# A change to a kernel

A Trainium2 kernel in raw Bass. Each change is traced through the code before it is run; then its result is given, and at the end why.

## The inputs

From the reference program:

~~~python
D_MODEL = 1024
BATCH = 1
SEQ = 512
DEPTH = 2
N_MIXERS = 2
N_MLA = (DEPTH + 1) // 2
N_HGRN = DEPTH // 2
MLA_HEADS = 8
MLA_Q_LORA = 512
MLA_KV_LORA = 256
MLA_NOPE = 128
MLA_ROPE = 64
MLA_V = 128
ROPE_BASE = 10000.0
ATTN_BLOCK = 128
HGRN_HEADS = 8
HGRN_DK = D_MODEL // HGRN_HEADS
HGRN_DV = D_MODEL // HGRN_HEADS
HGRN_CHUNK = 32
D_FF = 4 * D_MODEL
EPS = 1e-6
DEPTH_2 = 1
HEAD_DIM = 64
DSA_HEADS = 16
DSA_KV_DIM = 64
IDX_HEADS = 8
IDX_DIM = 32
DSA_TOPK = 256
NSA_HEADS = 16
NSA_KV_HEADS = 2
NSA_GROUP = NSA_HEADS // NSA_KV_HEADS
CMP_BLOCK = 32
CMP_STRIDE = 16
SEL_BLOCK = 64
SEL_TOPN = 4
WINDOW = 512
SSD_INNER = 2 * D_MODEL
SSD_HEAD_DIM = 64
SSD_HEADS = SSD_INNER // SSD_HEAD_DIM
SSD_GROUPS = 4
SSD_HPG = SSD_HEADS // SSD_GROUPS
SSD_STATE = 128
SSD_CONV_DIM = SSD_INNER + 2 * SSD_GROUPS * SSD_STATE
CONV_WIDTH = 4
SSD_CHUNK = 128
D_FF_2 = 4 * D_MODEL
Q_BLOCK = 128
NEG = -1e30
D_IN = sum(IN_SPLITS)
_drawn_inputs = setup_inputs
def setup_inputs(seed=0):
    out = dict(first_inputs(seed))
    for name, value in second_inputs(seed + 1).items():
        if name != "x":
            out[name + "_2"] = value
    return out
def setup_inputs(seed=0):
    import zlib
    import numpy as np
    out = dict(_drawn_inputs(seed))
    spreads = {}
    factors = {'hgrn_lb_logits': 8.0,
     'norm1_g_2': 6.174,
     'dsa_q_norm_2': 8.0,
     'dsa_k_norm_2': 8.0,
     'nsa_q_norm_2': 8.0,
     'nsa_k_norm_2': 8.0,
     'nsa_cmp_pos_2': 8.0,
     'ssd_conv_b_2': 8.0,
     'ssd_d_2': 8.0,
     'ssd_norm_g_2': 8.0,
     'norm2_g_2': 4.874}
    for name, (base, spread) in spreads.items():
        noise = np.random.default_rng([zlib.crc32(name.encode()), seed]).standard_normal(out[name].shape)
        drawn = base * np.exp(spread * noise) if base else spread * noise
        out[name] = jnp.asarray(drawn.astype(out[name].dtype))
    for name, factor in factors.items():
        out[name] = (out[name] * factor).astype(out[name].dtype)
    return out
~~~

## The kernel

This version passes the check below. Parts that the changes do not touch are left out, as marked.

~~~python
from contextlib import ExitStack
import numpy as np
import concourse.bass as bass
from concourse import mybir
P = 128
F32 = mybir.dt.float32
F32R = mybir.dt.float32r
I32 = mybir.dt.int32
ALU = mybir.AluOpType
ACT = mybir.ActivationFunctionType
AX_X = mybir.AxisListType.X
T = 512
D = 1024
NT = D // P
QT = T // P
RING = 4
BLK = 8
# ... lines 18 to 29 left out
GRPS, HPG = 4, 8
# ... lines 31 to 33 left out
PT_LEN = [T - P * k for k in range(QT)]
CAUSAL_AT = [0, 128, 384, 768]
COUNTS = [
    ("mla_in", 7), ("mla_rope", 2), ("mla_heads", 8), ("mla_o", 8),
    ("mlp0_up0", 16), ("mlp0_down0", 16), ("mlp0_up1", 16), ("mlp0_down1", 16),
    ("hgrn_heads", 32), ("hgrn_o", 8),
# ... lines 40 to 46 stand in the diff
N_BLOCKS = 0
for _name, _n in COUNTS:
    FIRST[_name] = N_BLOCKS
    N_BLOCKS += _n
SPLITS = [(0, FIRST["mla_rope"]), (FIRST["mla_o"], FIRST["nsa_cmp"]), (FIRST["dsa_out"], N_BLOCKS)]
def is_split(b):
# ... lines 53 to 57 left out
for _name, _n in [
    ("gains", 64), ("q_norm", 4), ("kv_norm", 2), ("lb", 16), ("o_norm", 1),
    ("norm1", 8), ("dsa_q", 1), ("dsa_k", 1), ("nsa_q", 1), ("nsa_k", 3), ("cmp_pos", 64),
    ("conv_w", 96), ("conv_b", 24), ("dt_bias", 1), ("a_log", 1), ("ssd_d", 16), ("ssd_norm", 16),
# ... lines 62 to 76 left out
    def put(name, v):
        v = np.asarray(v, np.float32).reshape(v.shape[0], -1)
        t[:v.shape[0], TABS[name]:TABS[name] + v.shape[1]] = v
# ... lines 80 to 114 left out
class Memory:
# ... lines 116 to 125 left out
        self.ssum = sb("ssum", T)
        self.root = sb("root", 96)
        self.inv = sb("inv", 96)
# ... lines 129 to 136 left out
        self.a_hi = at("a_hi", 0, NT, T, dt=F32R)
        self.hid_hi = at("hid_hi", 4096, 16, T, dt=F32R)
        self.hid_lo = at("hid_lo", 12288, 16, T, dt=F32R)
# ... lines 140 to 147 left out
        self.a2_lo = at("a2_lo", 35328, NT, T, dt=F32R)
        tiles = lambda x: x.rearrange("p s (b t) -> p (s b) t", t=T)
        self.in_hi, self.in_lo = tiles(self.ring_hi), tiles(self.ring_lo)
        self.ps = ctx.enter_context(nc.psum_tensor("ps", [P, 8 * T], F32))
    def sem(self, name):
        if name not in self.sem_of:
            self.sem_of[name] = self.new_sem(name)
        return self.sem_of[name]
    def past(self, name, kind):
        names = list(NORMS)
        return sum(NORMS[n][KINDS.index(kind)] for n in names[:names.index(name)])
    def norm_bank(self, name):
        return self.bank(6 if name.startswith("norm_") else 7)
    def bank(self, b, rows=slice(0, P)):
        return self.ps[rows, b * T:(b + 1) * T]
    def t(self, name, n, rows=slice(0, P), at=0):
        return self.tab[rows, TABS[name] + at:TABS[name] + at + n]
    def c(self, name, k=0, rows=slice(0, P)):
        return self.col[rows, COLS[name] + k:COLS[name] + k + 1]
# ... lines 167 to 175 left out
def stream_weights(sp, M, wall, blocks, behind_first):
# ... lines 177 to 179 left out
    def load(b, i=None):
# ... lines 181 to 183 left out
        else:
            sp.wait_ge(M.sem("blocks_used"), step + (b - RING + 1))
# ... lines 186 to 202 left out
def round_block(act, M, b, i=None, step=0, fresh=False):
    hi, _, slots = split_slot(M, b)
    wait_block(act, M, b, i, step)
    if not fresh:
        act.wait_ge(M.sem("blocks_used"), (0 if i is None else i * step) + (b - slots + 1))
    act.activation(hi, M.ring[:, b % RING, :], ACT.Copy).then_inc(M.sem("blocks_rounded"), 1)
def rest_block(dve, M, b, i=None, step=0):
    hi, lo, _ = split_slot(M, b)
    dve.wait_ge(M.sem("blocks_rounded"), (0 if i is None else i * step) + (splits_before(b) + 1))
    dve.tensor_tensor(lo, M.ring[:, b % RING, :], hi.bitcast(F32), ALU.subtract).then_inc(M.sem("blocks_split"), 1)
def wait_split(pe, M, b, i=None, step=0):
    count = splits_before(b) + 1
    pe.wait_ge(M.sem("blocks_split"), count if i is None else i * step + count)
def block_tile(M, b, j):
    return M.ring[:, b % RING, j * P:(j + 1) * P]
def wait_block(pe, M, b, i=None, step=0):
    need = 16 * (b // RING + 1)
    pe.wait_ge(M.sem(f"weights_in{b % RING}"), need if i is None else i * (16 * step // RING) + need)
def gemm_pe(pe, M, name, tiles, per_tile, rhs, unroll, banks=4, looped=True, first_wait=None):
    used, free = M.sem("blocks_used"), M.sem(f"{name}_free")
    def tile(i, u):
        pe.wait_ge(free, u + 1 if i is None else i * unroll + (u + 1))
        for blk in range(per_tile):
            b = FIRST[name] + u * per_tile + blk
            wait_block(pe, M, b, i, unroll * per_tile)
            for k in range(BLK):
                kk = blk * BLK + k
                if first_wait and u == 0:
                    first_wait(kk)
                mm = pe.matmul(M.bank(u % banks), block_tile(M, b, k), rhs(kk),
                               start=(kk == 0), stop=(kk == per_tile * BLK - 1))
            mm.then_inc(used, 1)
# ... lines 235 to 241 left out
def split_matmul(pe, M, out, b, k, hi, lo, start, stop):
    w_hi, w_lo = [x[:, k * P:(k + 1) * P] for x in split_slot(M, b)[:2]]
    pe.matmul(out, w_hi, hi, start=start, stop=False)
    pe.matmul(out, w_hi, lo, start=False, stop=False)
    return pe.matmul(out, w_lo, hi, start=False, stop=stop)
def gemm_split_pe(pe, M, name, tiles, per_tile, hi, lo, unroll, banks=4, first_wait=None, looped=True, base=0,
                  done=0, between={}):
    used, free = M.sem("blocks_used"), M.sem(f"{name}_free")
    def tile(i, u, wait=None):
        pe.wait_ge(free, u + 1 if i is None else i * unroll + (u + 1))
        for blk in range(per_tile):
            b = FIRST[name] + u * per_tile + blk
            wait_split(pe, M, b, i, unroll * per_tile)
            for k in range(BLK):
                kk = blk * BLK + k
                if wait:
                    wait(kk)
# ... lines 259 to 262 left out
            mm.then_inc(used, 1)
# ... lines 264 to 271 left out
def gemm_out(eng, M, name, tiles, per_tile, unroll, banks, move, looped=True, given=False, ahead=None):
    used, free = M.sem("blocks_used"), M.sem(f"{name}_free")
    if not given:
        eng.drain().then_inc(free, banks)
    def tile(i, u):
        first = FIRST[name] + u * per_tile
        done = first + per_tile
        for blk in range(per_tile - 1):
            if ahead:
                ahead(first + blk, i, unroll * per_tile)
        eng.wait_ge(used, done if i is None else i * (unroll * per_tile) + done)
        move(u if i is None else i * unroll + u, u).then_inc(free, 1)
# ... lines 284 to 294 left out
def norm_act_root(act, M, name, dim):
    act.wait_ge(M.sem("norm_total"), 1 + M.past(name, "total"))
    act.activation(M.root[:, 0:QT], M.norm_bank(name)[:, 0:QT], ACT.Sqrt, bias=M.eps, scale=1.0 / dim)\
       .then_inc(M.sem("norm_root"), 1)
def norm_total_pe(pe, M, bank, src, first=True, last=True):
    for c in range(QT):
        mm = pe.matmul(bank[:, c:c + 1], src[:, c * P:(c + 1) * P], M.t("ones", 1),
                       start=(first and c == 0), stop=last, skip_group_check=True)
    return mm
def norm_spread_pe(pe, M, bank, columns):
    for c in range(QT):
        mm = pe.matmul(bank[:, c * P:(c + 1) * P], columns(c), M.t("ident", P), start=True, stop=True)
    return mm
def norm_pe(pe, M, name, n):
    pe.wait_ge(M.sem("norm_summed"), n + M.past(name, "summed"))
    norm_total_pe(pe, M, M.norm_bank(name), M.ssum).then_inc(M.sem("norm_total"), 1)
    norm_root_pe(pe, M, name)
def norm_root_pe(pe, M, name):
    pe.wait_ge(M.sem("norm_inverse"), 1 + M.past(name, "inverse"))
    norm_spread_pe(pe, M, M.norm_bank(name), lambda c: M.inv[:, c:c + 1].broadcast_to([P, P]))\
        .then_inc(M.sem("norm_spread"), 1)
def norm_dve_root(dve, M, name):
    dve.wait_ge(M.sem("norm_root"), 1 + M.past(name, "root"))
    dve.reciprocal(M.inv[:, 0:QT], M.root[:, 0:QT]).then_inc(M.sem("norm_inverse"), 1)
    dve.wait_ge(M.sem("norm_spread"), 1 + M.past(name, "spread"))
def scale_dve(dve, M, name, src, dst, gain, n):
    for k in range(n):
        dve.scalar_tensor_tensor(out=dst(k), in0=src(k), scalar=gain(k), in1=M.norm_bank(name),
                                 op0=ALU.mult, op1=ALU.mult).then_inc(M.sem("norm_scaled"), 1)
# ... lines 324 to 353 left out
def att_divide_dve(dve, M, A, V, n, base, gate=None):
# ... lines 355 to 377 left out
def att_out_pe(pe, M, A, V, n, base, values, bank, rows=slice(0, P)):
    pe.wait_ge(M.sem(f"{A}_kept"), base + (n + 1))
    for k in range(QT):
        mm = pe.matmul(M.ps[rows, bank * T + k * P:(bank + 1) * T], values(k),
                       V.pt[:, PT_AT[k]:PT_AT[k] + PT_LEN[k]], start=(k == 0), stop=(k == QT - 1))
# ... lines 383 to 387 left out
        self.top, self.ntop, self.sum, self.inv = [
            rest[:, 1408 + 8 * n:1416 + 8 * n].rearrange("p (a b) -> p a b", b=QT) for n in range(4)]
# ... lines 390 to 393 left out
def to_m_act(act, M, name, per_tile, unroll, banks, ahead=None):
    squared, summed = M.sem("norm_squared"), M.sem("norm_summed")
    def move(t, u):
        act.wait_ge(summed, t + (1 + M.past(name, "summed")))
        act.activation(M.sq[:, u % 2, :], M.bank(u % banks), ACT.Square).then_inc(squared, 1)
        return act.activation(tile_at(M.m, t), M.bank(u % banks), ACT.Copy)
    gemm_out(act, M, name, NT, per_tile, unroll, banks, move, looped=False, ahead=ahead)
    norm_act_root(act, M, name, D)
def to_m_dve(dve, M, name, ahead=None):
    squared, summed = M.sem("norm_squared"), M.sem("norm_summed")
    dve.memset(M.ssum[:, :], 0.0)
    dve.drain().then_inc(summed, 2)
    for t in range(NT):
        dve.wait_ge(squared, t + 1 + M.past(name, "squared"))
        dve.tensor_tensor(M.ssum[:, :], M.ssum[:, :], M.sq[:, t % 2, :], ALU.add)
        dve.drain().then_inc(summed, 1)
# ... lines 410 to 422 left out
        self.angle, self.turns, self.rest = b[:, 24, :], b[:, 25, :], b[:, 26, :]
        self.scale = b[:, 23, :]
# ... lines 425 to 481 left out
def mla_in_pe(pe, M, between):
    for t in range(7):
# ... lines 484 to 486 left out
        for k in range(BLK):
            if t == 0:
                wait_scaled(pe, M, "norm_0")(k)
# ... lines 490 to 492 left out
        mm.then_inc(M.sem("blocks_used"), 1)
def mla_pe(pe, M, R):
    def total(name, n):
        pe.wait_ge(M.sem("norm_summed"), n + M.past(name, "summed"))
        norm_total_pe(pe, M, M.norm_bank(name), M.ssum).then_inc(M.sem("norm_total"), 1)
# ... lines 498 to 502 left out
    pe.wait_ge(M.sem("norm_scaled"), 4 + M.past("q_lora", "scaled"))
    pe.wait_ge(M.sem("mla_in_free"), 6)
    for pair in range(4):
# ... lines 506 to 511 left out
        mm.then_inc(M.sem("blocks_used" if pair % 2 else "rope_pairs"), 1)
# ... lines 513 to 516 left out
    pe.wait_ge(M.sem("norm_scaled"), 2 + M.past("kv_lora", "scaled"))
    pe.wait_ge(M.sem("mla_in_free"), 7)
    def head(h):
# ... lines 520 to 531 left out
        mm.then_inc(M.sem("blocks_used"), 1)
# ... lines 533 to 554 left out
def mla_act(act, M, R):
# ... lines 556 to 558 left out
    high = lambda k: act.activation(M.a_hi[:, k, :], M.h[:, k, :], ACT.Copy, scale=gain(k))\
        .then_inc(M.sem("tile_rounded"), 1)
    high(0)
    round_block(act, M, 0, fresh=True)
    for k in range(1, NT):
        high(k)
    round_block(act, M, 1, fresh=True)
    for k in range(NT):
        if k >= 2:
            act.wait_ge(M.sem("norm_summed"), k - 1 + M.past("norm_0", "summed"))
# ... lines 569 to 575 left out
    def square(name, n, first, dim):
        for k in range(n):
            act.wait_ge(M.sem("mla_in_free"), first + k + 1)
            if k >= 2:
                act.wait_ge(M.sem("norm_summed"), k - 1 + M.past(name, "summed"))
# ... lines 581 to 587 left out
    for pair in range(4):
        if pair % 2:
            act.wait_ge(M.sem("blocks_used"), FIRST["mla_rope"] + pair // 2 + 1)
# ... lines 591 to 595 left out
    def head(h):
        act.wait_ge(M.sem("blocks_used"), FIRST["mla_heads"] + h + 1)
# ... lines 598 to 603 left out
    for h in range(MLA_H):
# ... lines 605 to 610 left out
        act.activation(M.a_hi[:, h, :], M.bank(6), ACT.Copy).then_inc(M.sem("mla_y_high"), 1)
# ... lines 612 to 615 left out
def mla_dve(dve, M, R):
    gain = lambda k: M.c("gains", k)
    low = lambda k: deferred_low_dve(dve, M, "norm_0", k, gain)
    rest = lambda b: rest_block(dve, M, b)
# ... lines 620 to 633 left out
    dve.wait_ge(M.sem("norm_root"), 1 + M.past("norm_0", "root"))
    dve.reciprocal(M.inv[:, 0:QT], M.root[:, 0:QT]).then_inc(M.sem("norm_inverse"), 1)
    rest(5)
    dve.wait_ge(M.sem("norm_spread"), 1 + M.past("norm_0", "spread"))
    dve.tensor_copy(R.scale, M.norm_bank("norm_0"))
    dve.drain()
    def project(t):
        dve.wait_ge(M.sem("blocks_used"), t + 1)
# ... lines 642 to 645 left out
    def scale(name, first, n):
        scale_dve(dve, M, name, lambda k: R.proj[:, first + k, :], lambda k: R.proj[:, first + k, :],
                  lambda k: M.c("q_norm" if name == "q_lora" else "kv_norm", k), n)
# ... lines 649 to 671 left out
    norm_dve_root(dve, M, "kv_lora")
    scale("kv_lora", 4, 2)
# ... lines 674 to 677 left out
    def low_y(h):
        dve.wait_ge(M.sem("mla_y_high"), h + 1)
        dve.tensor_tensor(M.a_lo[:, h, :], M.bank(6), M.a_hi[:, h, :].bitcast(F32), ALU.subtract)\
           .then_inc(M.sem("mla_y"), 1)
    att_mask_dve(dve, M, "mla", R.att, 0, 0, mask, MLA_SCALE)
    for h in range(MLA_H):
# ... lines 684 to 688 left out
        for j in MLA_O_AT.get(h, ()):
            rest(FIRST["mla_o"] + j)
    low_y(MLA_H - 1)
    to_m_dve(dve, M, "mla_o", rest_ahead(dve, M))
    add_norm_deferred_dve(dve, M, "mla_o", lambda k: M.c("gains", 8 + k), "norm_1", lambda k: M.c("gains", 16 + k))
# ... lines 694 to 700 stand in the diff
def scaled_before(name):
    names = list(SPLIT_NORMS)
    return sum(SPLIT_NORMS[n] for n in names[:names.index(name)] if n not in DEFERRED)
def deferred_tile_act(act, M, norm, k, gain):
    act.activation(M.a_hi[:, k, :], M.h[:, k, :], ACT.Copy, scale=gain(k)).then_inc(M.sem("tile_rounded"), 1)
    if k >= 2:
        act.wait_ge(M.sem("norm_summed"), k - 1 + M.past(norm, "summed"))
    act.activation(M.sq[:, k % 2, :], M.h[:, k, :], ACT.Square).then_inc(M.sem("norm_squared"), 1)
def deferred_low_dve(dve, M, norm, k, gain):
    dve.wait_ge(M.sem("tile_rounded"), k + 1 + split_before(norm))
    dve.scalar_tensor_tensor(out=M.a_lo[:, k, :], in0=M.h[:, k, :], scalar=gain(k),
                             in1=M.a_hi[:, k, :].bitcast(F32), op0=ALU.mult, op1=ALU.subtract)\
       .then_inc(M.sem("norm_scaled"), 1)
def deferred_sum_dve(dve, M, norm, k):
    dve.wait_ge(M.sem("norm_squared"), k + 1 + M.past(norm, "squared"))
    if k == 0:
        dve.tensor_copy(M.ssum[:, :], M.sq[:, 0, :])
    else:
        dve.tensor_tensor(M.ssum[:, :], M.ssum[:, :], M.sq[:, k % 2, :], ALU.add)
    dve.drain().then_inc(M.sem("norm_summed"), 1)
def add_norm_deferred_dve(dve, M, branch, gain_m, norm, gain):
# ... lines 722 to 731 left out
def norm_total_once_pe(pe, M, norm):
    pe.wait_ge(M.sem("norm_summed"), NT + M.past(norm, "summed"))
    norm_total_pe(pe, M, M.norm_bank(norm), M.ssum).then_inc(M.sem("norm_total"), 1)
def split_norm_dve(dve, M, name, src, gain, hi, lo, before=None):
    def scale(k):
        if before:
            before(k)
        dve.scalar_tensor_tensor(out=M.sq[:, k % 2, :], in0=src(k), scalar=gain(k), in1=M.norm_bank(name),
                                 op0=ALU.mult, op1=ALU.mult).then_inc(M.sem("tile_scaled"), 1)
    n = SPLIT_NORMS[name]
    scale(0)
    for k in range(n):
        if k + 1 < n:
            dve.drain()
            scale(k + 1)
        dve.wait_ge(M.sem("tile_rounded"), k + 1 + split_before(name))
        dve.tensor_tensor(lo(k), M.sq[:, k % 2, :], hi(k).bitcast(F32), ALU.subtract)\
           .then_inc(M.sem("norm_scaled"), 1)
def split_norm_act(act, M, name, hi):
    for k in range(SPLIT_NORMS[name]):
        act.wait_ge(M.sem("tile_scaled"), k + 1 + scaled_before(name))
        act.activation(hi(k), M.sq[:, k % 2, :], ACT.Copy).then_inc(M.sem("tile_rounded"), 1)
    act.wait_ge(M.sem("norm_scaled"), SPLIT_NORMS[name] + M.past(name, "scaled"))
def split_input_dve(dve, M, name, gain, lo, before=None):
# ... lines 756 to 758 left out
def split_dve(dve, src, hi, lo):
    dve.tensor_copy(hi, src)
    dve.drain()
    dve.tensor_tensor(lo, src, hi.bitcast(F32), ALU.subtract)
    return dve.drain()
def first_tiles_pe(pe, M, name, norm, a_lo):
    for k in range(NT):
        wait_scaled(pe, M, norm)(k)
        for u in range(4):
# ... lines 768 to 772 left out
            if k == NT - 1:
                mm.then_inc(M.sem("blocks_used"), 1)
def mlp_pe(pe, M, name, norm, a_lo):
    total = lambda: norm_total_once_pe(pe, M, norm)
    spread = lambda: norm_root_pe(pe, M, norm)
# ... lines 778 to 795 left out
def hidden_act(act, M, name, part, root=None):
    used, free, ahead = M.sem("blocks_used"), M.sem(f"{name}_up{part}_free"), round_ahead(act, M)
    def tile(i, u):
        t = u if i is None else i * 4 + u
        act.wait_ge(used, t + (FIRST[f"{name}_up{part}"] + 1))
        act.wait_ge(M.sem(f"{name}_hidden"), t + (HALF * part + 1))
        act.activation(M.sq[:, u % 2, :], M.bank(u % 4), ACT.Relu).then_inc(free, 1)
# ... lines 803 to 810 left out
def hidden_dve(dve, M, name, part, norm, root=False):
    first = FIRST[f"{name}_up{part}"]
    def tile(i, u):
# ... lines 814 to 819 left out
        split_dve(dve, M.ssum[:, :], tile_at(M.hid_hi, t), tile_at(M.hid_lo, t)).then_inc(M.sem(f"{name}_hidden"), 1)
    if part == 0:
        dve.drain().then_inc(M.sem(f"{name}_hidden"), 2)
        rest_block(dve, M, first + RING)
        dve.wait_ge(M.sem("norm_root"), 1 + M.past(norm, "root"))
        dve.reciprocal(M.inv[:, 0:QT], M.root[:, 0:QT]).then_inc(M.sem("norm_inverse"), 1)
        rest_block(dve, M, first + 1 + RING)
        dve.wait_ge(M.sem("norm_spread"), 1 + M.past(norm, "spread"))
# ... lines 828 to 833 left out
    else:
        dve.wait_ge(M.sem("blocks_used"), first)
# ... lines 836 to 842 left out
def mlp_input_act(act, M, name, norm, branch, gain):
    act.drain().then_inc(M.sem(f"{name}_up0_free"), 4)
    for k in range(NT):
        act.wait_ge(M.sem("norm_added"), k + 1 + M.past(branch, "added"))
# ... lines 847 to 874 left out
def mlp_dve(dve, M, name, gain, norm):
# ... lines 876 to 884 left out
    def add(i, u):
        at = lambda n, per: n if i is None else i * per + n
        dve.wait_ge(M.sem("blocks_used"), at(FIRST[down] + 2 * (u + 1), 4))
# ... lines 888 to 891 left out
        dve.drain().then_inc(M.sem("norm_summed"), 1)
# ... lines 893 to 915 left out
        self.y_lo, self.y_hi = M.hid_lo[:, 0:8, :], M.hid_lo[:, 8:16, :]
# ... lines 917 to 949 left out
def hgrn_pe(pe, M, R):
    used = M.sem("blocks_used")
    readers = ["hg_banks_free", "hg_banks_free", "hg_v", "hg_gate_free"]
    def project(j, i, ahead, between=None):
# ... lines 954 to 963 left out
        mm.then_inc(used, 1)
# ... lines 965 to 975 left out
    def total(i):
        pe.wait_ge(M.sem("hg_squared"), i + 1)
        norm_total_pe(pe, M, M.bank(7), M.sq[:, 0, :]).then_inc(M.sem("hg_total"), 1)
    def spread(i):
# ... lines 980 to 1030 left out
    for k in range(BLK):
        wait_scaled(pe, M, "norm_2")(k)
        for j in range(4):
# ... lines 1034 to 1036 left out
            if k == 7:
                mm.then_inc(used, 1)
# ... lines 1039 to 1048 left out
def hgrn_act(act, M, R):
    hgrn_bounds_act(act, M, R)
    def keep_values(i, ahead):
        act.wait_ge(M.sem("blocks_used"), i * 4 + (FIRST["hgrn_heads"] + 4 * ahead + 3))
# ... lines 1053 to 1060 left out
        act.wait_ge(M.sem("blocks_used"), i * 4 + (FIRST["hgrn_heads"] + 4 * (ahead + 1)))
# ... lines 1062 to 1074 left out
        act.activation(R.e_neg, R.d_ref, ACT.Exp, scale=-1.0).then_inc(M.sem("hg_exp"), 1)
# ... lines 1076 to 1193 left out
        mm = pe.matmul(M.bank(7)[:, 8 * k + 2 * c:8 * k + 2 * c + 2], M.sq[:, k % 2, c * P:(c + 1) * P],
                       M.t("halves", P)[:, 0:P:64], start=True, stop=True)
    mm.then_inc(M.sem("norm_summed"), 1)
# ... lines 1197 to 1202 left out
    mm.then_inc(M.sem("norm_spread"), 1)
# ... lines 1204 to 1206 left out
    pe.wait_ge(M.sem("norm_inverse"), 1 + M.past(name, "inverse"))
    for k in range(n):
        if k >= 2:
            pe.wait_ge(M.sem("norm_scaled"), k - 1 + M.past(name, "scaled"))
# ... lines 1211 to 1214 left out
            act.wait_ge(M.sem("norm_summed"), k - 1 + M.past(name, "summed"))
        act.activation(M.sq[:, k % 2, :], src, ACT.Square).then_inc(M.sem("norm_squared"), 1)
    n = len(srcs)
    act.wait_ge(M.sem("norm_summed"), n + M.past(name, "summed"))
    act.activation(M.root[:, 0:8 * n], M.bank(7)[:, 0:8 * n], ACT.Sqrt, bias=M.eps, scale=1.0 / 64)\
       .then_inc(M.sem("norm_root"), 1)
def head_norms_dve(dve, M, name, srcs, gains):
    n = len(srcs)
    dve.wait_ge(M.sem("norm_root"), 1 + M.past(name, "root"))
    dve.reciprocal(M.inv[:, 0:8 * n], M.root[:, 0:8 * n]).then_inc(M.sem("norm_inverse"), 1)
    for k, (src, gain) in enumerate(zip(srcs, gains)):
        dve.wait_ge(M.sem("norm_spread"), k + 1 + M.past(name, "spread"))
        dve.scalar_tensor_tensor(out=src, in0=src, scalar=gain, in1=M.bank(6 + k % 2),
                                 op0=ALU.mult, op1=ALU.mult).then_inc(M.sem("norm_scaled"), 1)
# ... lines 1229 to 1232 left out
        self.top, self.ntop, self.sum, self.inv = [small[:, 16 * n:16 * n + 16].rearrange("p (a b) -> p a b", b=QT)
                                                   for n in range(4)]
# ... lines 1235 to 1241 left out
class Pairs:
    def __init__(self, M, name, unroll, q, view, staged, kinds, y, before, more=None):
# ... lines 1244 to 1249 left out
        self.before = before
# ... lines 1251 to 1277 left out
    def pe(self, pe, M, extra=None):
# ... lines 1279 to 1306 left out
        def out(i, n):
# ... lines 1308 to 1310 left out
            first, last = kind == 0, kind == len(self.kinds) - 1
# ... lines 1312 to 1375 left out
    def dve(self, dve, M, gate=None):
# ... lines 1377 to 1414 left out
def branch_out_pe(pe, M, name, y_hi, y_lo, per_tile, unroll, wait_y):
    used, blocks = M.sem("blocks_used"), 1 + per_tile
    with pe.Fori(0, NT // unroll) as i:
        for u in range(unroll):
            pe.wait_ge(M.sem(f"{name}_free"), i * unroll + (u + 1))
            b = FIRST[name] + u * blocks
            wait_split(pe, M, b, i, unroll * blocks)
            for k in range(BLK):
                mm = split_matmul(pe, M, M.bank(2 * (u % 2)), b, k, M.a_hi[:, k, :], M.a2_lo[:, k, :], k == 0, k == 7)
            mm.then_inc(used, 1)
            for blk in range(per_tile):
                wait_split(pe, M, b + 1 + blk, i, unroll * blocks)
                wait_y(blk)
                for k in range(BLK):
                    kk = blk * BLK + k
                    mm = split_matmul(pe, M, M.bank(2 * (u % 2) + 1), b + 1 + blk, k, y_hi[:, kk, :], y_lo[:, kk, :],
                                      kk == 0, kk == per_tile * BLK - 1)
                mm.then_inc(used, 1)
def branch_out_act(act, M, name, per_tile, unroll):
    with act.Fori(0, NT // unroll) as i:
        for u in range(unroll):
            act.wait_ge(M.sem(f"{name}_free"), i * unroll + (u + 1))
            act.wait_ge(M.sem("blocks_used"), i * (unroll * (1 + per_tile)) + FIRST[name] + u * (1 + per_tile) + 1)
            act.activation(M.sq[:, u % 2, :], M.bank(2 * (u % 2)), ACT.Sigmoid).then_inc(M.sem("gates_ready"), 1)
            for blk in range(1 + per_tile):
                round_block(act, M, FIRST[name] + u * (1 + per_tile) + blk + 2, i, unroll * (1 + per_tile))
def branch_out_dve(dve, M, name, per_tile, unroll, before, first=False, last=False):
    dve.drain().then_inc(M.sem(f"{name}_free"), 2)
    before()
    with dve.Fori(0, NT // unroll) as i:
        for u in range(unroll):
            for blk in range(per_tile):
                rest_block(dve, M, FIRST[name] + u * (1 + per_tile) + blk + 2, i, unroll * (1 + per_tile))
            dve.wait_ge(M.sem("gates_ready"), i * unroll + (u + 1 + NT * BRANCHES.index(name)))
            dve.wait_ge(M.sem("blocks_used"), i * (unroll * (1 + per_tile)) + FIRST[name] + (u + 1) * (1 + per_tile))
            t = i * unroll + u
            m = tile_at(M.m, t)
            if first:
                dve.tensor_tensor(m, M.bank(2 * (u % 2) + 1), M.sq[:, u % 2, :], ALU.mult)
            else:
                dve.tensor_tensor(M.ssum[:, :], M.bank(2 * (u % 2) + 1), M.sq[:, u % 2, :], ALU.mult)
                dve.drain()
                dve.tensor_tensor(m, m, M.ssum[:, :], ALU.add)
            dve.drain().then_inc(M.sem(f"{name}_free"), 1)
            rest_block(dve, M, FIRST[name] + u * (1 + per_tile) + per_tile + 2, i, unroll * (1 + per_tile))
            if last:
                split_dve(dve, m, tile_at(M.in_hi, t), tile_at(M.in_lo, t)).then_inc(M.sem("mix_split"), 1)
# ... lines 1462 to 1468 left out
class Dsa:
    def __init__(self, M):
# ... lines 1471 to 1485 left out
        last, at = M.carve(at, T)
# ... lines 1487 to 1493 left out
def dsa_pe(pe, M, R):
    used, free = M.sem("blocks_used"), M.sem("dsa_in_free")
# ... lines 1496 to 1534 left out
        act.wait_ge(M.sem("blocks_used"), FIRST["dsa_in"] + t + 1)
# ... lines 1536 to 1608 left out
    pool.wait_ge(M.sem("norm_scaled"), n + M.past(normed, "scaled"))
# ... lines 1610 to 1615 left out
        self.kc, self.vc, self.ks, self.vs, self.kw, self.vw, self.ng = [b[:, n, :] for n in range(7)]
# ... lines 1617 to 1662 left out
def nsa_pe(pe, M, R):
    used = M.sem("blocks_used")
    gemm_split_pe(pe, M, "nsa_in", 15, 1, lambda k: M.a_hi[:, k, :], lambda k: M.a2_lo[:, k, :], 15, looped=False)
    gemm_ready(pe, M, "nsa_in", 15, 4)
    for bank, src in ((6, R.vs), (7, R.vw), (3, R.ng)):
# ... lines 1668 to 1675 left out
    for b in range(8):
# ... lines 1677 to 1682 left out
        mm.then_inc(used, 1)
# ... lines 1684 to 1686 left out
    def first_branch(blk):
# ... lines 1688 to 1697 left out
        mm.then_inc(used, 1)
# ... lines 1699 to 1705 left out
    pe.wait_ge(M.sem("norm_inverse"), 1 + M.past("nsa_norm", "inverse"))
    for k in range(11):
        if k >= 2:
            pe.wait_ge(M.sem("norm_scaled"), k - 1 + M.past("nsa_norm", "scaled"))
        head_spread_pe(pe, M, k)
    first_branch(2)
    pe.wait_ge(M.sem("norm_scaled"), 11 + M.past("nsa_norm", "scaled"))
# ... lines 1713 to 1727 left out
    for blk in range(3, 16):
        first_branch(blk)
        if blk in (6, 7, 9, 10):
# ... lines 1731 to 1742 left out
def nsa_act(act, M, R):
# ... lines 1744 to 1759 left out
    def square(k):
        if k >= 2:
            act.wait_ge(M.sem("norm_summed"), k - 1 + M.past("nsa_norm", "summed"))
# ... lines 1763 to 1767 left out
    act.wait_ge(M.sem("blocks_used"), FIRST["nsa_cmp"] + 8)
# ... lines 1769 to 1781 left out
    act.wait_ge(M.sem("norm_summed"), 11 + M.past("nsa_norm", "summed"))
    act.activation(M.root[:, 0:88], M.bank(7)[:, 0:88], ACT.Sqrt, bias=M.eps, scale=1.0 / 64)\
       .then_inc(M.sem("norm_root"), 1)
    def gate(u):
        act.wait_ge(M.sem("blocks_used"), first + 2 * u + 1)
        if u >= 2:
            act.wait_ge(M.sem("dsa_out_free"), 2 + u - 1)
        act.activation(R.dsa_gate[u % 2], M.bank(2 * (u % 2)), ACT.Sigmoid).then_inc(M.sem("gates_ready"), 1)
# ... lines 1790 to 1793 left out
    def keep(n):
        act.wait_ge(M.sem("nsa_cmp_turned"), n + 1)
        act.activation(R.pt[:, QUARTERS[n], :], M.bank(4 + n), ACT.Copy).then_inc(M.sem("nsa_cmp_kept"), 1)
# ... lines 1797 to 1806 left out
    for blk in range(4, 16):
        ahead(blk)
        if blk in (6, 7, 9, 10):
# ... lines 1810 to 1814 left out
def nsa_dve(dve, M, R, dsa):
# ... lines 1816 to 1846 left out
    rest = lambda blk: rest_block(dve, M, first + blk)
    def first_branch(u):
        dve.wait_ge(M.sem("gates_ready"), u + 1)
        dve.wait_ge(M.sem("blocks_used"), first + 2 * u + 2)
        dve.tensor_tensor(M.m[:, u, :], M.bank(2 * (u % 2) + 1), R.dsa_gate[u % 2], ALU.mult)
        dve.drain().then_inc(M.sem("dsa_out_free"), 1)
    for blk in range(3):
# ... lines 1854 to 1928 left out
    dve.tensor_tensor(R.eq, R.eq, M.t("before", 64).unsqueeze(1).broadcast_to([P, 8, 64]), ALU.mult)
# ... lines 1930 to 1948 left out
    for blk in (14, 15):
# ... lines 1950 to 1954 left out
    def gate(i, u, half, kind):
        at = i * 2 + (16 * (kind + 1) + 8 * half + u)
        return tile_at(R.gates, at)
    R.pairs.dve(dve, M, gate)
    branch_out_dve(dve, M, "nsa_out", 1, 2, lambda: split_y_dve(dve, M, "nsa", R.y))
def input_norm_pe(pe, M, name):
    for k in range(NT):
        pe.wait_ge(M.sem("norm_squared"), k + 1 + M.past(name, "squared"))
        mm = norm_total_pe(pe, M, M.norm_bank(name), M.sq[:, k % 2, :], first=(k == 0), last=(k == NT - 1))
        mm.then_inc(M.sem("norm_summed"), 1)
    norm_root_pe(pe, M, name)
def wait_scaled(pe, M, name):
    return lambda k: pe.wait_ge(M.sem("norm_scaled"), k + 1 + M.past(name, "scaled"))
def input_norm_act(act, M, name, after, fill=None):
    for k in range(NT):
        if after:
            act.wait_ge(M.sem("norm_added"), k + 1 + M.past(after, "added"))
        if k >= 2:
            act.wait_ge(M.sem("norm_summed"), k - 1 + M.past(name, "summed"))
# ... lines 1974 to 1976 left out
    act.wait_ge(M.sem("norm_summed"), NT + M.past(name, "summed"))
    act.activation(M.root[:, 0:QT], M.norm_bank(name)[:, 0:QT], ACT.Sqrt, bias=M.eps, scale=1.0 / D)\
       .then_inc(M.sem("norm_root"), 1)
STEPS = 10
N_STATE = QT - 1
class Ssd:
    def __init__(self, M):
# ... lines 1984 to 1989 left out
        self.conv = [take(6), take(6)]
        self.gate = [take(4), take(4)]
# ... lines 1992 to 1998 left out
        self.sig = [M.sq[:, 0, :], M.sq[:, 1, :]]
        self.acum, self.dt = small[0:2]
        self.acol = small[2][:, 0:128].rearrange("p (c h) -> p c h", c=QT)
        self.dtc = small[2][:, 128:256].rearrange("p (c h) -> p c h", c=QT)
        self.to_end = small[2][:, 256:384].rearrange("p (c h) -> p c h", c=QT)
# ... lines 2004 to 2009 stand in the diff
    return x[:, e * 64:(e + 1) * 64]
def ssd_pe(pe, M, R):
    used = M.sem("blocks_used")
    ones_row = lambda k: M.t("ident", 1, at=k).broadcast_to([P, P])
    def project(g, s):
        n = STEPS * g + s + 1
        pe.wait_ge(M.sem("ssd_free"), n + 1)
        b = FIRST["ssd_in"] + n
# ... lines 2018 to 2023 stand in the diff
        pe.wait_ge(M.sem("ssd_x"), 6 * (g + 1))
        if g:
            pe.wait_ge(M.sem("ssd_y"), 4 * g)
        for c in range(QT):
            s = slice(c * P, (c + 1) * P)
# ... lines 2029 to 2061 left out
        bank = 6 if pair % 2 == 0 else 3
# ... lines 2063 to 2084 left out
    for s in range(3, STEPS):
        project(0, s)
    pe.wait_ge(M.sem("ssd_to_end"), 1)
    for g in range(GRPS):
        for s in range(STEPS):
            if s == 0:
                turn(g)
            if s == 1:
                states(g)
            if 2 <= s <= 8:
# ... lines 2095 to 2107 stand in the diff
        round_block(act, M, FIRST["ssd_in"] + n + 2)
        if s < 6:
            act.wait_ge(M.sem("ssd_conv"), 6 * g + s + 1)
            src = R.conv[g % 2][s]
        else:
            act.wait_ge(M.sem("blocks_used"), FIRST["ssd_in"] + n + 1)
            src = M.bank(n % 2)
        if n >= 3:
            act.wait_ge(M.sem("ssd_x"), conv_tiles(n - 2))
            if gate_tiles(n - 2):
                act.wait_ge(M.sem("ssd_gate"), gate_tiles(n - 2))
        act.activation(R.sig[n % 2], src, ACT.Sigmoid).then_inc(M.sem("ssd_sig"), 1)
    def mix(g, s):
        if s == 0:
            act.wait_ge(M.sem("ssd_b_turned"), g + 1)
            act.activation(R.b_tok, M.bank(2), ACT.Copy).then_inc(M.sem("ssd_b_kept"), 1)
        if 1 <= s <= 8:
            e = s - 1
            h = 8 * g + e
# ... lines 2127 to 2132 stand in the diff
            if k >= 2:
                act.wait_ge(M.sem("norm_summed"), k - 1 + M.past("ssd_norm", "summed"))
            act.activation(M.sq[:, k % 2, :], R.y[:, k, :], ACT.Square).then_inc(M.sem("norm_squared"), 1)
    round_block(act, M, FIRST["ssd_in"] + 2)
    act.activation(R.a[0:32, 0:1], M.c("a_log", rows=slice(0, 32)), ACT.Exp).then_inc(M.sem("small_done"), 1)
    act.wait_ge(M.sem("ssd_abs"), 1)
    act.activation(R.conv[1][1][0:32, :], R.conv[1][1][0:32, :], ACT.Exp, scale=-1.0).then_inc(M.sem("small_done"), 1)
# ... lines 2140 to 2142 left out
    for n, dst in enumerate((R.acol, R.dtc)):
        act.activation(dst, M.bank(2 + n).rearrange("p (c x) -> p c x", c=QT)[:, :, 0:32], ACT.Copy)
# ... lines 2145 to 2150 left out
    act.activation(R.to_end, R.to_end, ACT.Exp).then_inc(M.sem("ssd_to_end"), 1)
    for s in range(3, STEPS):
        project(0, s)
    for g in range(GRPS):
        for s in range(STEPS):
            if s != 1:
# ... lines 2157 to 2169 stand in the diff
    return 6 * ((n - 1) // STEPS) + min((n - 1) % STEPS + 1, 6) if n else 0
def gate_tiles(n):
    return n - conv_tiles(n)
def ssd_dve(dve, M, R):
    dve.drain().then_inc(M.sem("ssd_free"), 2)
    r32 = slice(0, 32)
    def project(g, s):
        n = STEPS * g + s + 1
        if s < 6:
            dve.wait_ge(M.sem("blocks_used"), FIRST["ssd_in"] + n + 1)
            tile = 4 * g + s if s < 4 else (16 + g if s == 4 else 20 + g)
            w = [M.c("conv_w", 24 * k + tile) for k in range(4)]
            out, src = R.conv[g % 2][s], M.bank(n % 2)
# ... lines 2183 to 2189 left out
            dve.nop().then_inc(M.sem("ssd_free"), 1)
            rest_block(dve, M, FIRST["ssd_in"] + n + 2)
        else:
            dve.wait_ge(M.sem("ssd_sig"), n)
            dve.tensor_tensor(R.gate[g % 2][s - 6], M.bank(n % 2), R.sig[n % 2], ALU.mult)
            dve.drain().then_inc(M.sem("ssd_gate"), 1)
            dve.nop().then_inc(M.sem("ssd_free"), 1)
# ... lines 2197 to 2210 left out
    def mix(g, s):
# ... lines 2212 to 2226 left out
        if 1 <= s <= 8:
# ... lines 2228 to 2231 left out
                dve.wait_ge(M.sem("ssd_out_mm"), h - 1)
            for c in range(QT):
                w = slice(c * P, (c + 1) * P)
                dve.tensor_scalar(R.decay[e % 2][:, w], M.bank(4 + e % 2)[:, w], R.acol[:, c, h:h + 1], 0.0,
                                  ALU.subtract, ALU.min)
# ... lines 2237 to 2242 stand in the diff
            if k == 0:
                dve.tensor_copy(M.ssum[:, :], M.sq[:, 0, :])
            else:
                dve.tensor_tensor(M.ssum[:, :], M.ssum[:, :], M.sq[:, k % 2, :], ALU.add)
            dve.drain().then_inc(M.sem("norm_summed"), 1)
    def pair_out(g, k):
# ... lines 2249 to 2251 left out
        dve.scalar_tensor_tensor(out=y, in0=R.conv[g % 2][k], scalar=M.c("ssd_d", pair),
                                 in1=M.bank(6 if pair % 2 == 0 else 3), op0=ALU.mult, op1=ALU.add)
        dve.drain()
        dve.tensor_tensor(y, y, R.gate[g % 2][k], ALU.mult)
        dve.drain().then_inc(M.sem("ssd_y"), 1)
    xa, ab, s_, t_, p_ = [R.conv[1][k][r32, :] for k in range(5)]
    dve.memset(R.acum, 0.0)
    dve.memset(R.dt, 0.0)
    dve.wait_ge(M.sem("blocks_used"), FIRST["ssd_in"] + 1)
    dve.tensor_scalar(xa, M.bank(0, r32), M.c("dt_bias", rows=r32), None, ALU.add)
    dve.drain().then_inc(M.sem("ssd_free"), 1)
    rest_block(dve, M, FIRST["ssd_in"] + 2)
# ... lines 2264 to 2295 left out
    dve.tensor_tensor(flat(R.to_end), M.bank(4)[:, 0:P], flat(R.acol), ALU.subtract)
    dve.drain().then_inc(M.sem("ssd_to_end_log"), 1)
    for s in range(3, STEPS):
        project(0, s)
    for g in range(GRPS):
        for s in range(STEPS):
            if s == 1:
                states(g)
# ... lines 2304 to 2321 stand in the diff
        if s < 6:
            n = STEPS * g + s + 1
            pool.wait_ge(M.sem("ssd_sig"), n)
            x = R.conv[g % 2][s]
            pool.tensor_tensor(x, x, R.sig[n % 2], ALU.mult).then_inc(M.sem("ssd_x"), 1)
    def mix(g, s):
# ... lines 2328 to 2336 left out
        if 1 <= s <= 8:
            e = s - 1
            pool.wait_ge(M.sem("ssd_exp_c"), 8 * g + e + 1)
            pool.tensor_tensor(R.c_dec[e % 2], R.c_dec[e % 2], R.conv[g % 2][5], ALU.mult)\
                .then_inc(M.sem("ssd_c_dec"), 1)
    for s in range(STEPS):
        project(0, s)
    for g in range(GRPS):
        for s in range(STEPS):
# ... lines 2346 to 2351 left out
def to_h_dve(dve, M, name, per_tile, unroll, banks, looped=True, ahead=None, base=0, given=False):
# ... lines 2353 to 2355 left out
    gemm_out(dve, M, name, NT, per_tile, unroll, banks, move, looped=looped, ahead=ahead, given=given)
def tail_pe(pe, M):
    pe.wait_ge(M.sem("ssd_out_free"), NT + 2)
    pe.wait_ge(M.sem("mix_split"), NT)
    gemm_split_pe(pe, M, "mix_out", NT, 1, lambda k: M.in_hi[:, k, :], lambda k: M.in_lo[:, k, :], 4)
    mlp_pe(pe, M, "ff", "norm_5", M.a_lo)
def tail_act(act, M):
# ... lines 2363 to 2365 left out
        deferred_tile_act(act, M, "norm_5", k, gain)
# ... lines 2367 to 2370 left out
    act.wait_ge(M.sem("blocks_used"), FIRST["ff_up0"])
# ... lines 2372 to 2386 left out
def tail_dve(dve, M):
# ... lines 2388 to 2391 left out
    for t in range(NT):
        dve.wait_ge(M.sem("blocks_used"), FIRST["mix_out"] + t + 1)
# ... lines 2394 to 2415 left out
def program(nc, wall, cols, tabs, pos, x, out, residual):
    with ExitStack() as ctx:
        M = Memory(nc, ctx)
        M.residual = residual
        M.eps = EPS
# ... lines 2421 to 2434 left out
        def _(pool):
# ... lines 2436 to 2440 left out
            pool.wait_ge(M.sem("blocks_used"), FIRST["mix_out"] - 2)
# ... lines 2442 to 2493 left out
def lay_weights(v):
    wall = np.zeros((N_BLOCKS, P, BLK * P), np.float32)
    def put(name, tiles):
        n = dict(COUNTS)[name]
        tiles = np.asarray(tiles)
        full = np.zeros((n * BLK, P, P), np.float32)
        full[:len(tiles)] = tiles
        wall[FIRST[name]:FIRST[name] + n] = full.reshape(n, BLK, P, P).transpose(0, 2, 1, 3).reshape(n, P, BLK * P)
# ... lines 2502 to 2528 left out
    def branch(n, w_out):
        g = pack(w["mg"][:, n * D:(n + 1) * D]).reshape(NT, NT, P, P)
        o = pack(w_out).reshape(NT, -1, P, P)
        return np.concatenate([g, o], 1).reshape(-1, P, P)
    put("dsa_out", branch(0, v["w_br_dsa_2"][0]))
    nq = w["nq"].reshape(D, 2, 8, 64).transpose(0, 2, 1, 3).reshape(D, 1024)
    ng = w["ng"].reshape(D, 2, 8, 3).transpose(0, 3, 1, 2).reshape(D, 48)
# ... lines 2536 to 2540 left out
    put("nsa_cmp", both.reshape(-1, P, P))
    w_nsa = v["w_br_nsa_2"][0].reshape(2, 8, 64, D).transpose(1, 0, 2, 3).reshape(D, D)
    put("nsa_out", branch(1, w_nsa))
    z, sx = w["sz"], w["sx"]
    order = [wide(w["sdt"])]
    for g in range(GRPS):
# ... lines 2547 to 2553 stand in the diff
def lay_columns(v):
    c = np.zeros((P, N_COLS), np.float32)
    def put(name, x, k=0):
        x = np.asarray(x)
        c[:x.shape[0], COLS[name] + k:COLS[name] + k + x.shape[1]] = x
    rows = lambda x: np.asarray(x).reshape(-1, P).T
# ... lines 2560 to 2565 left out
    twice = lambda x: np.concatenate([np.asarray(x)] * 2, -1).reshape(-1, P).T
# ... lines 2567 to 2570 left out
    put("cmp_pos", twice(v["nsa_cmp_pos_2"][0].reshape(64, 64)))
# ... lines 2572 to 2602 left out
~~~

## The check

Each version is built for the chip and then run in the instruction-level simulator with its race detector on. The run must end, and the outputs must be finite and agree with the reference within bounds. A version can fail by a data race, a semaphore race, a deadlock, NaN or inf, wrong values, a read of memory that it has not written, or a refusal by the build. The simulator fills memory that was never written with NaN and refuses most reads of bytes that still belong to an earlier tile. The race detector takes semaphore waits and drains, with what follows from them, as order. Queue order serves between TensorE's matmuls and transposes, except in the row-tile case below; on another engine it does not order a compute instruction's write after an earlier compute instruction's read, whatever the distance. It also counts as data races, when nothing orders them, two engines on one PSUM bank and 32-partition quadrant, reads included; two matmuls from different row tiles of one tiling mode into one bank and quadrant; and two Pool instructions in which different Q7 cores both read or both write the same 16 partitions, the cores being counted from each operand's start partition. A wait on an engine's compute instruction covers its earlier compute instructions. Most reads of SBUF or PSUM bytes last written under another tensor's name are refused, padding included.

## Change 1, to the kernel above

~~~diff
--- before.py
+++ after.py
@@ -40,7 +40,7 @@
     ("mlp1_up0", 16), ("mlp1_down0", 16), ("mlp1_up1", 16), ("mlp1_down1", 16),
     ("dsa_in", 14), ("nsa_in", 15), ("nsa_cmp", 8),
     ("dsa_out", 16), ("nsa_out", 16),
-    ("ssd_in", 41), ("ssd_out", 24), ("mix_out", 8),
+    ("ssd_in", 41), ("ssd_gate", 8), ("ssd_out", 16), ("mix_out", 8),
     ("ff_up0", 16), ("ff_down0", 16), ("ff_up1", 16), ("ff_down1", 16),
 ]
 FIRST = {}
@@ -694,7 +694,7 @@
 HALF = 16
 DOWN = 4
 SPLIT_NORMS = {"norm_0": 8, "norm_1": 8, "norm_2": 8, "norm_3": 8, "norm_4": 8, "ssd_norm": 16, "norm_5": 8}
-DEFERRED = ("norm_0", "norm_1", "norm_3", "norm_5")
+DEFERRED = ("norm_0", "norm_1", "norm_3", "ssd_norm", "norm_5")
 def split_before(name):
     names = list(SPLIT_NORMS)
     return sum(SPLIT_NORMS[n] for n in names[:names.index(name)])
@@ -2004,6 +2004,10 @@
         self.chunk_decay = small[2][:, 384:512].rearrange("p (c h) -> p c h", c=QT)
         self.a = small[3][:, 0:2]
         self.y = M.big[:, 16:32, :]
+        self.out_gate = self.conv[0][2:6] + self.gate[0]
+        free = [0, 1, 6, 7, 8, 9, 10, 11]
+        self.y_hi = lambda k: M.a_hi[:, k, :] if k < NT else M.hid_hi[:, free[k - NT], :]
+        self.y_lo = lambda k: M.hid_lo[:, k, :]
 def ssd_block(g, s):
     return FIRST["ssd_in"] + 1 + STEPS * g + s
 def head_cols(x, e):
@@ -2018,6 +2022,15 @@
         wait_split(pe, M, b)
         for k in range(BLK):
             mm = split_matmul(pe, M, M.bank(n % 2), b, k, M.a_hi[:, k, :], M.a2_lo[:, k, :], k == 0, k == 7)
+        mm.then_inc(used, 1)
+    def gate(s):
+        if s == 1:
+            pe.wait_ge(M.sem("ssd_gate"), 4 * GRPS)
+        pe.wait_ge(M.sem("ssd_free"), STEPS * GRPS + s + 2)
+        b = FIRST["ssd_gate"] + s
+        wait_split(pe, M, b)
+        for k in range(BLK):
+            mm = split_matmul(pe, M, M.bank((s + 1) % 2), b, k, M.a_hi[:, k, :], M.a2_lo[:, k, :], k == 0, k == 7)
         mm.then_inc(used, 1)
     def turn(g):
         cv = R.conv[g % 2]
@@ -2095,13 +2108,31 @@
                 cumulated(g, s - 1)
             if g + 1 < GRPS:
                 project(g + 1, s)
+            elif s < NT:
+                gate(s)
             if s == 1:
                 cumulated(g, 0)
             if s >= 2:
                 output(g, s - 2)
-    norm_pe(pe, M, "ssd_norm", 16)
-    branch_out_pe(pe, M, "ssd_out", M.hid_lo, M.hid_hi, 2, 4,
-                  lambda blk: pe.wait_ge(M.sem("norm_scaled"), BLK * (blk + 1) + M.past("ssd_norm", "scaled")))
+    ssd_out_pe(pe, M, R)
+def ssd_out_pe(pe, M, R):
+    pe.wait_ge(M.sem("ssd_free"), STEPS * GRPS + 3 + NT)
+    for t in range(NT):
+        pe.wait_ge(M.sem("ssd_out_free"), t + 1)
+        for blk in range(2):
+            b = FIRST["ssd_out"] + 2 * t + blk
+            wait_split(pe, M, b)
+            for k in range(BLK):
+                kk = BLK * blk + k
+                if t == 0:
+                    if kk == 6:
+                        pe.wait_ge(M.sem("norm_summed"), 16 + M.past("ssd_norm", "summed"))
+                        norm_total_pe(pe, M, M.norm_bank("ssd_norm"), M.ssum).then_inc(M.sem("norm_total"), 1)
+                    if kk == 12:
+                        norm_root_pe(pe, M, "ssd_norm")
+                    pe.wait_ge(M.sem("norm_scaled"), kk + 1 + M.past("ssd_norm", "scaled"))
+                mm = split_matmul(pe, M, M.bank(2 * (t % 2) + 1), b, k, R.y_hi(kk), R.y_lo(kk), kk == 0, kk == 15)
+            mm.then_inc(M.sem("blocks_used"), 1)
 def ssd_act(act, M, R):
     def project(g, s):
         n = STEPS * g + s + 1
@@ -2127,6 +2158,14 @@
             act.wait_ge(M.sem("ssd_seg"), h + 1)
             act.activation(R.c_dec[e % 2], M.bank(4 + e % 2), ACT.Exp).then_inc(M.sem("ssd_exp_c"), 1)
             act.activation(R.decay[e % 2], R.decay[e % 2], ACT.Exp).then_inc(M.sem("ssd_decay"), 1)
+    def gate(s):
+        act.wait_ge(M.sem("blocks_used"), FIRST["ssd_gate"] + s + 1)
+        act.activation(R.out_gate[s], M.bank((s + 1) % 2), ACT.Copy).then_inc(M.sem("ssd_free"), 1)
+        round_block(act, M, FIRST["ssd_gate"] + s + 2)
+    def high(ks):
+        for k in ks:
+            act.activation(R.y_hi(k), R.y[:, k, :], ACT.Copy, scale=M.c("ssd_norm", k))\
+               .then_inc(M.sem("tile_rounded"), 1)
     def squares(s):
         for k in ssd_squares(s):
             act.wait_ge(M.sem("ssd_y"), k + 1)
@@ -2157,13 +2196,24 @@
                 mix(g, s)
             if g + 1 < GRPS:
                 project(g + 1, s)
+            elif s < NT:
+                gate(s)
             if s == 1:
                 mix(g, s)
             if g + 1 == GRPS:
                 squares(s)
+                if s == 8:
+                    high(range(0, 4))
+    high(range(4, 12))
     norm_act_root(act, M, "ssd_norm", 2048)
-    split_norm_act(act, M, "ssd_norm", lambda k: M.hid_lo[:, k, :])
-    branch_out_act(act, M, "ssd_out", 2, 4)
+    high(range(12, 16))
+    for t in range(NT):
+        act.activation(R.out_gate[t], R.out_gate[t], ACT.Sigmoid).then_inc(M.sem("gates_ready"), 1)
+        if t < 4:
+            continue
+        round_block(act, M, FIRST["ssd_out"] + t - 2)
+    for b in range(6, 2 * NT + 2):
+        round_block(act, M, FIRST["ssd_out"] + b)
 def ssd_squares(s):
     return {9: [14, 15]}.get(s, [2 * (s - 1), 2 * s - 1] if 1 <= s <= 7 else [])
 def conv_tiles(n):
@@ -2237,6 +2287,12 @@
             dve.drain().then_inc(M.sem("ssd_seg"), 1)
         if s >= 4 and s % 2 == 0:
             pair_out(g, s // 2 - 2)
+    def low(ks):
+        for k in ks:
+            dve.wait_ge(M.sem("tile_rounded"), k + 1 + split_before("ssd_norm"))
+            dve.scalar_tensor_tensor(out=R.y_lo(k), in0=R.y[:, k, :], scalar=M.c("ssd_norm", k),
+                                     in1=R.y_hi(k).bitcast(F32), op0=ALU.mult, op1=ALU.subtract)\
+               .then_inc(M.sem("norm_scaled"), 1)
     def sums(s):
         for k in ssd_squares(s):
             dve.wait_ge(M.sem("norm_squared"), k + 1 + M.past("ssd_norm", "squared"))
@@ -2304,18 +2360,46 @@
             else:
                 mix(g, s)
             if s == 9:
+                if g + 1 == GRPS:
+                    low(range(0, 4))
                 pair_out(g, 3)
             if g + 1 < GRPS:
                 project(g + 1, s)
+            elif s < NT:
+                rest_block(dve, M, FIRST["ssd_gate"] + s + 2)
             if s == 1:
                 mix(g, s)
             if g + 1 == GRPS:
                 sums(s)
-    norm_dve_root(dve, M, "ssd_norm")
-    def scale():
-        split_norm_dve(dve, M, "ssd_norm", lambda k: R.y[:, k, :], lambda k: M.c("ssd_norm", k),
-                       lambda k: M.hid_lo[:, k, :], lambda k: M.hid_hi[:, k, :])
-    branch_out_dve(dve, M, "ssd_out", 2, 4, scale, last=True)
+    ssd_out_dve(dve, M, R, low)
+def ssd_out_dve(dve, M, R, low):
+    dve.drain().then_inc(M.sem("ssd_out_free"), 2)
+    rest = lambda b: rest_block(dve, M, FIRST["ssd_out"] + b)
+    low(range(4, 12))
+    dve.wait_ge(M.sem("norm_root"), 1 + M.past("ssd_norm", "root"))
+    dve.reciprocal(M.inv[:, 0:QT], M.root[:, 0:QT]).then_inc(M.sem("norm_inverse"), 1)
+    low(range(12, 16))
+    def scale(t):
+        dve.wait_ge(M.sem("gates_ready"), 2 * NT + t + 1)
+        dve.tensor_tensor(R.out_gate[t], R.out_gate[t], M.norm_bank("ssd_norm"), ALU.mult)
+        dve.drain()
+    rest(2)
+    dve.wait_ge(M.sem("norm_spread"), 1 + M.past("ssd_norm", "spread"))
+    scale(0)
+    scale(1)
+    for t in range(NT):
+        if t:
+            rest(2 * t + 2)
+        dve.wait_ge(M.sem("blocks_used"), FIRST["ssd_out"] + 2 * t + 2)
+        m = M.m[:, t, :]
+        dve.tensor_tensor(M.ssum[:, :], M.bank(2 * (t % 2) + 1), R.out_gate[t], ALU.mult)
+        dve.drain()
+        dve.tensor_tensor(m, m, M.ssum[:, :], ALU.add)
+        dve.drain().then_inc(M.sem("ssd_out_free"), 1)
+        rest(2 * t + 3)
+        split_dve(dve, m, M.in_hi[:, t, :], M.in_lo[:, t, :]).then_inc(M.sem("mix_split"), 1)
+        if t + 2 < NT:
+            scale(t + 2)
 def ssd_pool(pool, M, R):
     heads = lambda x: x.rearrange("p (h d) -> p h d", d=64)
     def project(g, s):
@@ -2547,7 +2631,9 @@
         order += [sx[:, 512 * g:512 * (g + 1)], sx[:, 2048 + P * g:2048 + P * (g + 1)],
                   sx[:, 2560 + P * g:2560 + P * (g + 1)], z[:, 512 * g:512 * (g + 1)]]
     put("ssd_in", pack(np.concatenate(order, 1)))
-    put("ssd_out", branch(2, v["w_br_ssd_2"][0]))
+    last = branch(2, v["w_br_ssd_2"][0]).reshape(NT, 3 * BLK, P, P)
+    put("ssd_gate", last[:, :BLK].reshape(-1, P, P))
+    put("ssd_out", last[:, BLK:].reshape(-1, P, P))
     put("mix_out", pack(v["w_out_2"][0]))
     put_mlp("ff", v["w_ff1_2"][0], v["w_ff2_2"][0])
     return wall
~~~

### Trace

1. Diff in order.
- `COUNTS`: "ssd_out" 24 becomes "ssd_gate" 8 plus "ssd_out" 16.
- `DEFERRED` gains "ssd_norm".
- `Ssd` gains `out_gate`, `y_hi`, `y_lo` over conv[0], gate[0], `a_hi`, `hid_hi` and `hid_lo`.
- PE: `gate(s)` on banks 0/1 with `ssd_free`, and `ssd_out_pe` on banks 1, 3 and 7.
- ACT: `gate`, `high`, the sigmoids and the rounding.
- DVE: `low`, the rests and `ssd_out_dve`.
- `lay_weights` is cut in two.

2. Weights. `branch(2, ...)` gives 8 + 16 tiles for each t. `last[:, :BLK]` is 64 tiles, which is 8 blocks; the remainder is 128 tiles, 16 blocks, t-major. `FIRST["mix_out"]` is unchanged because 8+16=24. PE reads blocks 2t and 2t+1, so the order agrees.

3. `ssd_free` totals. DVE gives 2, then 1 for dt, then 40: 43. Tile n waits n+1. Gate s is tile 41+s on bank (s+1)%2, the same as (41+s)%2, and waits 42+s. The final wait is 51 = 43+8, so every increment is needed there.

4. Can gate 1's wait for 43 be met by 42 from DVE plus ACT's gate 0? On numbers alone it can, and bank 0 would then still be in use by tile 40. The line `pe.wait_ge(M.sem("ssd_gate"), 4 * GRPS)` covers that tile's read. DVE's nop increment comes after the `ssd_gate` drain, so that wait does not cover the nop itself. Before gate(1), PE runs `states(3)`, which needs the turned x. Pool has no PSUM access and ACT's printed mix(3,0) copies only b_tok, so DVE's mix(3,0), issued after project(3,9), is the natural writer. Those lines are left out, so this ordering is probable rather than printed. Gate 2 waits 44 after `wait_split` of ssd_gate+1. Its rest belongs to project(3,9), in a left-out line, presumably after the nop.

5. Rounding and rests. Project(3,9), n=40, rounds ssd_in+42 = ssd_gate+1. ACT gates 0..7 round ssd_gate+2..+9, ending at ssd_out+1. Sigmoids t=4..7 round ssd_out 2..5, then `range(6, 18)` rounds 6..17, the last two being mix_out 0 and 1. DVE rests gate+2..+9, then `rest(2)`, then 3, then 4 and 5, up to 16 and 17. The sequences are equal, with no gap.

6. Is `out_gate` free at g=3, s=0? conv[0] and gate[0] belong to group 2. ACT's mix(3,0) waits `ssd_b_turned` 4, PE's turn(3) waits `ssd_y` 12, and that covers every pair_out of group 2. Pool's c_dec read of conv[0][5] feeds PE's output, which precedes turn(3). The slots are free. conv is indexed as `R.conv[1][1][0:32, :]`, so it is a list and `[2:6] + gate[0]` concatenates 8 tiles.

7. `y_hi` for k<8 overwrites `a_hi`. `high(range(0, 4))` runs at s==8, after ACT waited `blocks_used` FIRST["ssd_gate"]+8 in gate(7), so PE has finished reading `a_hi`.
For k≥8 it uses hid_hi 0, 1 and 6..11. The layout lines are left out, but the list matches conv[0][0:2] and conv[1] with `out_gate` at 2..5 and 12..15. ACT writes these after `squares(9)`, which waits `ssd_y` 16. By then pair_out(3,3), and through it PE and Pool, are done with conv[1]. ACT's own earlier sigmoid reads of conv[1] are ordered by the chain through `ssd_sig`, Pool, PE and DVE.

8. Does `low` at s==9 destroy y that is still needed? The old code put its high half in hid_lo, which fits y lying there; `y_lo(k)` would then overwrite y[k] in place. Squares 0..13 precede `high(0..3)` on ACT, and `tile_rounded` covers earlier ACT work. Squares 14 and 15 precede `high(4..)`. pair_out(3,3) writes tile 15 only. In place or elsewhere, each tile's readers are finished.

9. Counts. `tile_rounded` gets 16, and `split_before` still counts ssd_norm as 16. `norm_scaled` gets 16 from `low`. `scaled_before` drops ssd_norm, but the only later entry, norm_5, is deferred. `gates_ready` waits 16+t+1, with 16 from the earlier branches.

10. Cycle check at t=0. ACT does high 4..11, then waits `norm_total`. PE's kk=6 needs scaled 6 and summed 16, both supplied before DVE waits for the root. DVE then gives the inverse and low 12..15 after ACT's high 12..15. PE's kk=12 waits the inverse, spreads, and needs scaled 13. Block 0 ends at kk=7 and releases round 2 at ACT t=4, which releases `rest(2)`. Block 1 ends and releases round 3. For t=1, `rest(4)` waits round 4, which waits block 2; PE's t=1 needs free 2, already given. For t=7, round 17 waits on the last block under two slots, which PE finishes after DVE's t=5. The chain advances.

11. Same-engine hazards. The sigmoid reads `out_gate` written by ACT's Copy. PE waits `ssd_free` 51, then signals `norm_total`, and ACT waits that in `norm_act_root`, so the read is ordered. DVE overwrites `ssum` after `norm_root`, which follows PE's total. Its later rewrites have drains between. `scale(t)` writes `out_gate` after `gates_ready` and drains before use.

12. PSUM. Bank 1 was gate 6's, released by the wait for 51; bank 3's pair_out read is before the DVE drain giving `ssd_out_free`. The norm total and spread touch bank 7, apart from the open group in bank 1, so by the Trainium skill's PSUM page their start flags clear no bits of it. DVE's last read of bank 7 is at t=5. Operands are legal: each tensor op has at most one PSUM tensor.

13. Pool's wait for `FIRST["mix_out"] - 2` formerly meant that the last gate block was done. Now tile 7 still reads `a_hi` then. Its later lines are left out; a reload of `h` cannot lie in `a_hi`, since `deferred_tile_act` reads h while writing `a_hi`. `a2_lo` is already free.

14. Arithmetic: (W·(y·g))·inv·sigmoid equals the old product, because inv depends only on the token column.

15. Weighing. No fault follows from the printed lines. The riskiest access is gate 1's reuse of bank 0, closed for data by the `ssd_gate` wait of 16; the mixed increments at 43 leave a residual semaphore risk. The forecast is a pass.

Verdict before the run: it passes the check (chance of passing: 76 in 100).

### Result

The version passed the check. It also gave the right result on a Trainium2 chip.

## Why change 1 passed

A near version failed with a data race:

~~~text
RaceCondition: Single-core race (core 0)
READ(big_50) without proper synchronization with prior op WRITE(big_50) which is DVE instruction #2653, but this READ is only synchronized with DVE instructions through #2651.
Prior Instruction I-18049 : DVE TensorTensor wait:S[gates_ready]>=17 out=[dt.float32@big_50_set+1024:[[16384, 128], [1, 512]]] in=[dt.float32@big_50_set+1024:[[16384, 128], [1, 512]], dt.float32@ps_set+3584:[[4096, 128], [1, 512]]] op=AluOpType.mult 
[cut]
~~~

From that version to this one:

~~~diff
--- before.py
+++ after.py
@@ -2383,4 +2383,5 @@
         dve.wait_ge(M.sem("gates_ready"), 2 * NT + t + 1)
         dve.tensor_tensor(R.out_gate[t], R.out_gate[t], M.norm_bank("ssd_norm"), ALU.mult)
+        dve.drain()
     rest(2)
     dve.wait_ge(M.sem("norm_spread"), 1 + M.past("ssd_norm", "spread"))
~~~

The easiest place to break is the two-op chain on the Vector queue. `scale(t)` multiplies `R.out_gate[t]` in place, and the loop then reads it in `dve.tensor_tensor(M.ssum[:, :], M.bank(2 * (t % 2) + 1), R.out_gate[t], ALU.mult)`. `dve.drain()` at the end of `scale` orders the write before that read.

The near version lacks exactly that line. Its prior op waits `gates_ready`>=17, which is 2·8+0+1, so it is `scale(0)`. It writes `big_50_set+1024`, tile 2 and so `conv[0][2]`, and reads `ps_set+3584`, which is bank 7. The reader is cut; likely it is the t=0 multiply.

The wait between them, on `blocks_used`, covers only DVE work that PE itself waited for. That ends at `norm_scaled` 16, the last `low`. Counting `rest(2)` between, this fits #2651 before #2653.

The rule comes from the message, and the Trainium skill's VectorE page says likewise that queue order and the pipeline flush do not make a same-engine read-after-write safe. In place of the drain, the near version has only `scale(1)` and that wait.

The trace in hindsight. The forecast was right. Step 11 decided it: it names the in-place write of `out_gate` and closes it with "drains before use". Step 15 ranked bank 0's reuse as riskier than this pair, but the near version broke at the drain.

The recounts hold: `ssd_free` 43 and 51, `gates_ready` 16+t+1, rounds 2 to 17.

Steps 4, 6, 7, 8, 10 and 13 lean on left-out lines: the slot count, the layout, group 3's mixing and Pool's tail. The message's offset supports the layout of step 7. The pass settles for the checker the doubts of steps 4 and 13.

To carry over. When a change makes one Vector instruction update a tile that a later Vector instruction reads, look for a drain or a wait that covers the write; a wait on PE's progress covers only the Vector work PE had waited for, itself or through a chain of other engines' waits.
